# Staging buffers for the adaLN modulation loads, and queue placement of the small parameter loads at kernel start

A Trainium2 kernel in Tile, reviewed for correctness before it was run.

## The reference

~~~python
import jax, jax.numpy as jnp
from jax import lax
import numpy as np
D_MODEL = 1024
BATCH = 1
SEQ = 2048
DEPTH = 1
D_MIX = D_MODEL
N_DN_HEADS = 4
DN_HEAD_DIM = 128
D_DN = N_DN_HEADS * DN_HEAD_DIM
D_SC = D_MIX - D_DN
N_SC_GROUPS = 4
DN_CONV = 4
SC_CONV = 3
CHUNK = 64
D_FF = 4 * D_MODEL
EPS = 1e-6
D_IN = 4 * D_DN + 2 * N_DN_HEADS + 3 * D_SC
SPLIT_OFFSETS = (3 * D_DN, 4 * D_DN, 4 * D_DN + N_DN_HEADS, 4 * D_DN + 2 * N_DN_HEADS,
                 4 * D_DN + 2 * N_DN_HEADS + D_SC, 4 * D_DN + 2 * N_DN_HEADS + 2 * D_SC)
kernel_name = "hymba_deltanet_shortconv_adaln_sandwich"
def rmsnorm(x, w):
    xf = x.astype(jnp.float32)
    y = xf * lax.rsqrt(jnp.mean(xf * xf, axis=-1, keepdims=True) + EPS)
    return (y * w.astype(jnp.float32)).astype(x.dtype)
def l2norm(t):
    return t * lax.rsqrt(jnp.sum(t * t, axis=-1, keepdims=True) + EPS)
def causal_depthwise_conv(x, w):
    width = w.shape[0]
    return lax.conv_general_dilated(
        x, w[:, None, :].astype(x.dtype), window_strides=(1,), padding=[(width - 1, 0)],
        dimension_numbers=('NWC', 'WIO', 'NWC'), feature_group_count=x.shape[-1])
def gated_delta_rule_chunked(q, k, v, g, beta):
    bsz, seq, nh, dh = q.shape
    n = seq // CHUNK
    def chunks(t):
        t = t.reshape((bsz, n, CHUNK, nh) + t.shape[3:])
        return jnp.moveaxis(jnp.moveaxis(t, 1, 0), 3, 2)
    q = chunks(q * (dh ** -0.5))
    k = chunks(k)
    v = chunks(v)
    beta = chunks(beta)
    g_cum = jnp.cumsum(chunks(g), axis=-1)
    tri_incl = jnp.tril(jnp.ones((CHUNK, CHUNK), dtype=bool))
    tri_strict = jnp.tril(jnp.ones((CHUNK, CHUNK), dtype=bool), -1)
    diff = g_cum[..., :, None] - g_cum[..., None, :]
    decay = jnp.exp(jnp.where(tri_incl, diff, -jnp.inf))
    k_beta = k * beta[..., None]
    v_beta = v * beta[..., None]
    m = jnp.where(tri_strict, jnp.einsum('nbhid,nbhjd->nbhij', k_beta, k) * decay, 0.0)
    eye = jnp.eye(CHUNK, dtype=m.dtype)
    t_inv = lax.linalg.triangular_solve(m + eye, jnp.broadcast_to(eye, m.shape),
                                        left_side=True, lower=True, unit_diagonal=True)
    u = jnp.einsum('nbhij,nbhjd->nbhid', t_inv, v_beta)
    w = jnp.einsum('nbhij,nbhjd->nbhid', t_inv, k_beta * jnp.exp(g_cum)[..., None])
    attn = jnp.einsum('nbhid,nbhjd->nbhij', q, k) * decay
    def step(state, inp):
        q_c, k_c, u_c, w_c, a_c, g_c = inp
        v_new = u_c - jnp.einsum('bhcd,bhde->bhce', w_c, state)
        o_c = (jnp.einsum('bhcd,bhde->bhce', q_c * jnp.exp(g_c)[..., None], state)
               + jnp.einsum('bhij,bhje->bhie', a_c, v_new))
        g_last = g_c[..., -1]
        k_dec = k_c * jnp.exp(g_last[..., None] - g_c)[..., None]
        state = (state * jnp.exp(g_last)[..., None, None]
                 + jnp.einsum('bhcd,bhce->bhde', k_dec, v_new))
        return state, o_c
    s0 = jnp.zeros((bsz, nh, dh, dh), dtype=q.dtype)
    _, o = lax.scan(step, s0, (q, k, u, w, attn, g_cum))
    o = jnp.moveaxis(jnp.moveaxis(o, 2, 3), 0, 1)
    return o.reshape(bsz, seq, nh, dh)
def token_mixer(h, w_in, dn_conv_w, dn_a_log, dn_dt_bias, dn_norm_w, sc_conv_w, w_out):
    bsz, seq, _ = h.shape
    proj = h @ w_in
    qkv, z, a, b, s_b, s_c, s_h = jnp.split(proj, SPLIT_OFFSETS, axis=-1)
    qkv = jax.nn.silu(causal_depthwise_conv(qkv, dn_conv_w)).astype(jnp.float32)
    q, k, v = [t.reshape(bsz, seq, N_DN_HEADS, DN_HEAD_DIM) for t in jnp.split(qkv, 3, axis=-1)]
    q, k = l2norm(q), l2norm(k)
    g = -jnp.exp(dn_a_log.astype(jnp.float32)) * jax.nn.softplus(
        a.astype(jnp.float32) + dn_dt_bias.astype(jnp.float32))
    beta = jax.nn.sigmoid(b.astype(jnp.float32))
    o = gated_delta_rule_chunked(q, k, v, g, beta)
    zg = jax.nn.silu(z.astype(jnp.float32).reshape(bsz, seq, N_DN_HEADS, DN_HEAD_DIM))
    o_dn = (rmsnorm(o, dn_norm_w) * zg).astype(h.dtype).reshape(bsz, seq, D_DN)
    y_sc = s_b * causal_depthwise_conv(s_c * s_h, sc_conv_w)
    return jnp.concatenate([o_dn, y_sc], axis=-1) @ w_out
def setup_inputs(seed: int = 0) -> dict:
    key = jax.random.key(seed)
    ks = jax.random.split(key, 20)
    L, D = DEPTH, D_MODEL
    def nrm(k, shape, scale):
        return jax.random.normal(k, shape, jnp.float32) * scale
    def gain(k, shape):
        return 1.0 + 0.02 * jax.random.normal(k, shape, jnp.float32)
    dt = jnp.exp(jax.random.uniform(ks[9], (L, N_DN_HEADS), jnp.float32,
                                    float(np.log(1e-3)), float(np.log(1e-1))))
    return {
        "x": jax.random.normal(ks[0], (BATCH, SEQ, D), jnp.float32),
        "c": jax.random.normal(ks[1], (BATCH, D), jnp.float32),
        "w_ada": nrm(ks[2], (L, D, 6 * D), 0.5 * D ** -0.5),
        "b_ada": nrm(ks[3], (L, 6 * D), 0.01),
        "pre_mix_norm_w": gain(ks[4], (L, D)),
        "post_mix_norm_w": gain(ks[5], (L, D)),
        "w_in": nrm(ks[6], (L, D, D_IN), D ** -0.5),
        "dn_conv_w": nrm(ks[7], (L, DN_CONV, 3 * D_DN), DN_CONV ** -0.5),
        "dn_a_log": jnp.log(jax.random.uniform(ks[8], (L, N_DN_HEADS), jnp.float32, 1.0, 16.0)),
        "dn_dt_bias": dt + jnp.log(-jnp.expm1(-dt)),
        "dn_norm_w": gain(ks[10], (L, DN_HEAD_DIM)),
        "sc_conv_w": nrm(ks[11], (L, SC_CONV, D_SC), SC_CONV ** -0.5),
        "w_out": nrm(ks[12], (L, D_MIX, D), D_MIX ** -0.5),
        "pre_ffn_norm_w": gain(ks[13], (L, D)),
        "post_ffn_norm_w": gain(ks[14], (L, D)),
        "w_ff1": nrm(ks[15], (L, D, D_FF), D ** -0.5),
        "w_ff2": nrm(ks[16], (L, D_FF, D), D_FF ** -0.5),
    }
def reference(x, c, w_ada, b_ada, pre_mix_norm_w, post_mix_norm_w, w_in, dn_conv_w,
              dn_a_log, dn_dt_bias, dn_norm_w, sc_conv_w, w_out, pre_ffn_norm_w,
              post_ffn_norm_w, w_ff1, w_ff2):
    c_act = jax.nn.silu(c)
    for l in range(DEPTH):
        mod = (c_act @ w_ada[l] + b_ada[l])[:, None, :]
        sh_m, sc_m, g_m, sh_f, sc_f, g_f = jnp.split(mod, 6, axis=-1)
        h = rmsnorm(x, pre_mix_norm_w[l]) * (1.0 + sc_m) + sh_m
        y = token_mixer(h, w_in[l], dn_conv_w[l], dn_a_log[l], dn_dt_bias[l],
                        dn_norm_w[l], sc_conv_w[l], w_out[l])
        x = x + g_m * rmsnorm(y, post_mix_norm_w[l])
        h = rmsnorm(x, pre_ffn_norm_w[l]) * (1.0 + sc_f) + sh_f
        y = jnp.square(jax.nn.relu(h @ w_ff1[l])) @ w_ff2[l]
        x = x + g_f * rmsnorm(y, post_ffn_norm_w[l])
    return x
_drawn_inputs = setup_inputs
def setup_inputs(seed=0):
    import zlib
    import numpy as np
    out = dict(_drawn_inputs(seed))
    spreads = {}
    factors = {'b_ada': 3.697,
     'pre_mix_norm_w': 5.832,
     'post_mix_norm_w': 8.0,
     'dn_norm_w': 194.056,
     'pre_ffn_norm_w': 27.233,
     'post_ffn_norm_w': 113.027,
     'dn_a_log': 3.265,
     'dn_dt_bias': 3.0}
    for name, (base, spread) in spreads.items():
        noise = np.random.default_rng([zlib.crc32(name.encode()), seed]).standard_normal(out[name].shape)
        drawn = base * np.exp(spread * noise) if base else spread * noise
        out[name] = __import__('jax').numpy.asarray(drawn.astype(out[name].dtype))
    for name, factor in factors.items():
        out[name] = (out[name] * factor).astype(out[name].dtype)
    return out
~~~

## The kernel before

This version passed the check below.

Parts that the change does not touch are left out, as marked.

~~~python
from contextlib import ExitStack
import concourse.bass as bass
import concourse.tile as tile
from concourse import mybir
from concourse.masks import make_identity
from concourse._compat import with_exitstack
F32 = mybir.dt.float32
F32R = mybir.dt.float32r
BF16 = mybir.dt.bfloat16
I32 = mybir.dt.int32
AF = mybir.ActivationFunctionType
ALU = mybir.AluOpType
P = 128
SEQ = 2048
DM = 1024
KT = DM // P
DFF = 4096
TB = 512
NB = SEQ // TB
NT = TB // P
NH = 4
EPS = 1e-6
GRP = 8
NHALF = 5
EARLY = [[4], [0], [8, 5], []]
OFF_Z, OFF_AB, OFF_SB, OFF_SC, OFF_SH = 1536, 2048, 2056, 2568, 3080
@with_exitstack
def hybrid_layer(
# ... lines 29 to 35 left out
    post_mix_norm_w: bass.AP,
    w_in: bass.AP,
    dn_conv_w: bass.AP,
    dn_a_log: bass.AP,
    dn_dt_bias: bass.AP,
    dn_norm_w: bass.AP,
    sc_conv_w: bass.AP,
# ... lines 43 to 48 left out
):
    nc = tc.nc
    V, A, G, T = nc.vector, nc.scalar, nc.gpsimd, nc.tensor
    x, out = x[0], out[0]
    w_ada, w_in, w_out, w_ff1, w_ff2 = w_ada[0], w_in[0], w_out[0], w_ff1[0], w_ff2[0]
    const = ctx.enter_context(tc.tile_pool(name="const", bufs=1))
    big = ctx.enter_context(tc.tile_pool(name="big", bufs=1))
    opnd = ctx.enter_context(tc.tile_pool(name="opnd", bufs=2))
    work = ctx.enter_context(tc.tile_pool(name="work", bufs=2))
    small = ctx.enter_context(tc.tile_pool(name="small", bufs=2))
    psum = ctx.enter_context(tc.tile_pool(name="psum", bufs=1, space=bass.MemoryType.PSUM))
    dram = ctx.enter_context(tc.tile_pool(name="dram", bufs=2, space=bass.MemoryType.DRAM))
    def ps_acc():
        return psum.tile([P, TB], F32, name="acc", bufs=4)
    def ps_tp():
        return psum.tile([P, TB], F32, name="tp", bufs=2)
    def ps_d():
        return psum.tile([P, 2, 256], F32, name="pd", bufs=2)
    def slot_a(dtype=F32):
        return big.tile([P, 1024], dtype, name="sa", bufs=15)
    def slot_b(dtype=F32):
        return big.tile([P, 1024], dtype, name="sb", bufs=7)
    def t2():
        return work.tile([P, TB], F32, name="t2", bufs=4)
    def stage():
        return work.tile([P, 1024], F32, name="w1s", bufs=3)
    def junk(n, ph):
        return work.tile([P, n], BF16, name="jk_" + ph, bufs=1)
    const.tile([P, 32], F32, name="pad")
    ident = const.tile([P, P], F32, name="ident")
    make_identity(nc, ident)
    ones = const.tile([P, P], F32, name="ones")
    V.memset(ones, 1.0)
    tri = const.tile([P, P], F32, name="tri")
    G.affine_select(out=tri, in_=ones, pattern=[[1, P]], base=0, channel_multiplier=-1,
                    compare_op=ALU.is_ge, fill=0.0)
    low_r = const.tile([P, P], F32R, name="low_r")
    V.tensor_tensor(out=low_r, in0=ones, in1=tri, op=ALU.subtract)
    low = low_r.bitcast(F32)
    bdm = const.tile([P, 4, 32], F32, name="bdm")
    V.memset(bdm, 0.0)
    for q in range(4):
        V.memset(bdm[32 * q:32 * q + 32, q, :], 1.0)
    crow = t2()[0:8, 0:P]
    nc.sync.dma_start(out=crow, in_=c[0].rearrange("(t f) -> t f", f=P))
    ps = ps_tp()
    T.transpose(out=ps[:, 0:8], in_=crow, identity=ident[0:8, 0:8])
    c_act = const.tile([P, KT], F32, name="c_act")
    c_exp = const.tile([P, KT], F32, name="c_exp")
    V.tensor_scalar(out=c_exp, in0=ps[:, 0:8], scalar1=-1.0, scalar2=87.0, op0=ALU.mult, op1=ALU.min)
    A.activation(out=c_exp, in_=c_exp, func=AF.Exp)
    V.tensor_scalar(out=c_exp, in0=c_exp, scalar1=1.0, scalar2=None, op0=ALU.add)
    V.reciprocal(out=c_exp, in_=c_exp)
    V.tensor_tensor(out=c_act, in0=ps[:, 0:8], in1=c_exp, op=ALU.mult)
    def ada_acc(part, acc):
        for k in range(KT):
            st = stage()
            nc.sync.dma_start(out=st, in_=w_ada[k * P:(k + 1) * P, part * DM:(part + 1) * DM])
            if k == 0:
                V.tensor_scalar(out=acc, in0=st, scalar1=c_act[:, 0:1], scalar2=None, op0=ALU.mult)
            else:
                V.scalar_tensor_tensor(out=acc, in0=st, scalar=c_act[:, k:k + 1], in1=acc,
                                       op0=ALU.mult, op1=ALU.add)
        return [acc[:, 0:TB], acc[:, TB:DM]]
    def ada_load(qd):
        if qd % 2:
            sts = []
            for _ in range(2):
                w = opnd.tile([P, 2, KT, P], F32R, name="w1h", bufs=3).bitcast(F32)
                w = w.rearrange("p a k f -> p a (k f)")
                sts += [w[:, 0], w[:, 1]]
        else:
            sts = [slot_b() for _ in range(4)]
        for k0, st in zip(range(0, KT, 2), sts):
            for n in range(2):
                c0 = n * DM + qd * 256
                nc.sync.dma_start(out=st.rearrange("p (k n f) -> p k n f", k=2, n=2)[:, :, n],
                                  in_=w_ada[k0 * P:(k0 + 2) * P, c0:c0 + 256]
                                  .rearrange("(k p) f -> p k f", p=P))
        return sts
    def ada_first(sts):
        acc = t2()
        for k in range(KT):
            sj = sts[k // 2][:, (k % 2) * TB:(k % 2 + 1) * TB]
            if k == 0:
                V.tensor_scalar(out=acc, in0=sj, scalar1=c_act[:, 0:1], scalar2=None, op0=ALU.mult)
            else:
                V.scalar_tensor_tensor(out=acc, in0=sj, scalar=c_act[:, k:k + 1], in1=acc,
                                       op0=ALU.mult, op1=ALU.add)
        return [acc[:, 256:512], acc[:, 0:256]]
    def ada_affine(acc_sc, acc_sh, c_sc, c_w, c_sh, tag):
        ps = ps_tp()
        w = acc_sc.shape[-1] // P
        for n, acc in enumerate((acc_sc, acc_sh)):
            for j in range(w):
                T.matmul(out=ps[:, n * w + j:n * w + j + 1], lhsT=acc[:, j * P:(j + 1) * P],
                         rhs=ones[:, 0:1], start=True, stop=True)
        mod = const.tile([P, 2, w], F32, name="mod_" + tag)
        sc, sh = mod[:, 0], mod[:, 1]
        for j in range(w):
            A.activation(out=sc[:, j:j + 1], in_=ps[:, j:j + 1], func=AF.Identity,
                         scale=cols[:, c_w + j:c_w + j + 1], bias=cols[:, c_sc + j:c_sc + j + 1])
            A.activation(out=sh[:, j:j + 1], in_=ps[:, w + j:w + j + 1], func=AF.Identity,
                         bias=cols[:, c_sh + j:c_sh + j + 1])
        return sc, sh
    def ada_gate(gt, part, norm_w):
        for half in range(2):
            hs = slice(half * TB, (half + 1) * TB)
            bt = t2()
            nc.sync.dma_start(out=bt, in_=b_ada[:, part * DM + half * TB:part * DM + (half + 1) * TB]
                              .broadcast_to([P, TB]))
            wt = t2()
            nc.sync.dma_start(out=wt, in_=norm_w[:, hs].broadcast_to([P, TB]))
            ps = ps_tp()
            T.matmul(out=ps, lhsT=ones, rhs=gt[:, hs], start=True, stop=True)
            V.tensor_tensor(out=bt, in0=ps, in1=bt, op=ALU.add)
            V.tensor_tensor(out=gt[:, hs], in0=bt, in1=wt, op=ALU.mult)
    def rsqrt(y, v, n, ph):
        z = small.tile([P, 16 if n > 1 else 1], F32, name="rs_z_" + ph, bufs=2)[:, 0:n]
# ... lines 168 to 178 left out
        p = small.tile([P, 16 if n > 1 else 1], F32, name="rs_p_" + ph, bufs=2)[:, 0:n]
# ... lines 180 to 185 left out
    def rms_scale(parts, ph):
        v = small.tile([P, 1], F32, name="rms_v_" + ph, bufs=4)
# ... lines 188 to 192 left out
        y = small.tile([P, 1], F32, name="rms_y_" + ph, bufs=4)
        rsqrt(y, v, 1, ph)
        return y
    def meansq(src):
        s = small.tile([P, 1], F32, name="ss_w", bufs=8)
        A.activation(out=junk(DM, "w")[:, :src.shape[-1]], in_=src, func=AF.Square,
                     scale=float(DM) ** -0.5, accum_out=s)
        return s
    def load_x(b, t):
        t0 = b * TB + t * P
        xt = slot_a()
        nc.sync.dma_start(out=xt, in_=x[t0:t0 + P, :])
        return xt
    def norm_x(xt):
        r = rms_scale([meansq(xt)], "p")
        V.tensor_scalar(out=xt, in0=xt, scalar1=r, scalar2=None, op0=ALU.mult)
        return xt
    def split(hi, lo, src, eng=V):
        A.copy(out=hi, in_=src)
        eng.tensor_tensor(out=lo, in0=src, in1=hi, op=ALU.subtract)
    def new_hT():
        return [big.tile([P, 2, TB], F32R, name=f"h{k}", bufs=1) for k in range(KT)]
    def to_hT(hT, xn, half, mod, ks=range(0, KT, 2), eng=V):
        cs = slice(half * 256, half * 256 + 256)
        for k0 in ks:
            w = KT // len(mod)
            s, t = mod[k0 // w]
            tp = ps_tp()
# ... lines 221 to 224 left out
            for j in range(2):
                k = k0 + j
                tmp = t2()[:, 0:256]
                src, sk, tk = tp[:, j * 256:(j + 1) * 256], s[:, k % w:k % w + 1], t[:, k % w:k % w + 1]
                if eng is A or j:
# ... lines 230 to 235 left out
    def cols_of(src, f0):
        return src[:, f0:f0 + P].rearrange("(k p) f -> p k f", p=P)
    held, pend = {}, []
    def flush(n):
        while len(pend) > n:
            dst, src = pend.pop(0)
            nc.sync.dma_start(out=dst, in_=src)
    def load_w1(mat, c0, eng=V, keep=False, hold=True):
        key = (mat.tensor.name, c0)
        st = None
        if key not in held:
            st = stage().rearrange("p (k f) -> p k f", k=KT)
            nc.sync.dma_start(out=st, in_=cols_of(mat, c0))
            flush(2)
        if keep:
            w = [slot_a(F32R).rearrange("p (k f) -> p k f", k=KT) for _ in range(2)]
        else:
            hl = opnd.tile([P, 2, KT, P], F32R, name="w1h", bufs=3)
            w = [hl[:, 0], hl[:, 1]]
        if st is None:
            wc = held[key]
            if keep:
                for a in range(2):
                    nc.sync.dma_start(out=w[a].bitcast(F32), in_=wc[:, a])
            else:
                nc.sync.dma_start(out=hl.bitcast(F32), in_=wc)
            return w
        split(w[0], w[1], st, eng)
        if hold:
            wc = dram.tile([P, 2, KT, P], F32, name=f"wc{len(held)}", bufs=1)
# ... lines 266 to 268 left out
            else:
                pend.append((wc, hl.bitcast(F32)))
        return w
    def load_w2(src):
        st = stage().rearrange("p (j f) -> p j f", j=2)
        nc.sync.dma_start(out=st, in_=src)
        flush(2)
        hl = opnd.tile([P, 2, KT, P], F32R, name="w1h", bufs=3)
        hl = hl.rearrange("p a k f -> p a (k f)").rearrange("p a (j f) -> p a j f", j=2)
        split(hl[:, 0], hl[:, 1], st)
        return hl
    def proj(ps, w, hT, c0=0, c1=TB, ks=range(KT)):
        for k in ks:
            for n, (a, b) in enumerate(((0, 0), (0, 1), (1, 0))):
                T.matmul(out=ps[:, c0:c1], lhsT=w[a][:, k, :], rhs=hT[k][:, b, c0:c1],
                         start=(k == 0 and n == 0), stop=(k == KT - 1 and n == 2))
    def mm3(ps, lhs, rhs, start, stop):
        for n, (a, b) in enumerate(((0, 0), (0, 1), (1, 0))):
            T.matmul(out=ps, lhsT=lhs[a], rhs=rhs[b], start=(start and n == 0), stop=(stop and n == 2))
    def bc(ap, shape):
        return ap.broadcast_to(shape)
    rows = t2()[0:109, 0:P]
    segs = [
        (0, 48, dn_conv_w[0].rearrange("w (t f) -> (w t) f", f=P)),
        (48, 12, sc_conv_w[0].rearrange("w (t f) -> (w t) f", f=P)),
        (60, 8, pre_mix_norm_w[0].rearrange("(t f) -> t f", f=P)),
        (68, 8, pre_ffn_norm_w[0].rearrange("(t f) -> t f", f=P)),
        (76, 16, b_ada[0, 0:2048].rearrange("(t f) -> t f", f=P)),
        (92, 16, b_ada[0, 3072:5120].rearrange("(t f) -> t f", f=P)),
        (108, 1, dn_norm_w),
    ]
    for r0, n, src in segs:
        nc.scalar.dma_start(out=rows[r0:r0 + n, :], in_=src)
    xn0 = [load_x(0, t) for t in range(NT)]
    quarters = [ada_load(0)]
    cols = const.tile([P, 109], F32, name="cols")
    ps = ps_tp()
    T.transpose(out=ps[:, :109], in_=rows, identity=ident[:109, :109])
    V.tensor_copy(out=cols, in_=ps[:, :109])
    for c_sc, c_w in ((84, 60), (100, 68)):
        cs = cols[:, c_sc:c_sc + 8]
        V.scalar_tensor_tensor(out=cs, in0=cs, scalar=1.0, in1=cols[:, c_w:c_w + 8], op0=ALU.add,
                               op1=ALU.mult)
    conv_w = cols[:, 0:48].rearrange("p (w t) -> p w t", w=4)
    sc_w = cols[:, 48:60].rearrange("p (w t) -> p w t", w=3)
    dn_w = cols[:, 108:109]
    quarters.append(ada_load(1))
    alog = const.tile([P, NH], F32, name="alog")
    nc.sync.dma_start(out=alog, in_=dn_a_log.broadcast_to([P, NH]))
    neg_a = const.tile([P, NH], F32, name="neg_a")
    dtb = const.tile([P, NH], F32, name="dtb")
    nc.sync.dma_start(out=dtb, in_=dn_dt_bias.broadcast_to([P, NH]))
    wab_s = t2()[:, 0:64].rearrange("p (k f) -> p k f", k=KT)
    nc.sync.dma_start(out=wab_s, in_=w_in[:, OFF_AB:OFF_AB + 8].rearrange("(k p) f -> p k f", p=P))
    wab = const.tile([P, KT, 16], F32R, name="wab")
    V.tensor_copy(out=wab[:, :, 0:8], in_=wab_s)
    V.tensor_tensor(out=wab[:, :, 8:16], in0=wab_s, in1=wab[:, :, 0:8], op=ALU.subtract)
    r0 = const.tile([P, 2, NT], F32, name="r0")
    for t in range(NT):
        A.activation(out=junk(DM, "w"), in_=xn0[t], func=AF.Square, scale=float(DM) ** -0.5,
                     accum_out=r0[:, 0, t:t + 1])
    V.tensor_scalar(out=r0[:, 0], in0=r0[:, 0], scalar1=EPS, scalar2=None, op0=ALU.add)
    rsqrt(r0[:, 1], r0[:, 0], NT, "d")
    for t in range(NT):
        A.activation(out=xn0[t], in_=xn0[t], func=AF.Copy, scale=r0[:, 1, t:t + 1])
    ada = {}
    S = []
    for h in range(NH):
        s = const.tile([P, P], F32, name=f"S{h}")
        V.memset(s, 0.0)
        S.append(s)
    halo = const.tile([P, 12, 3], F32, name="halo")
    V.memset(halo, 0.0)
    halo_s = const.tile([P, 4, 2], F32, name="halo_s")
    V.memset(halo_s, 0.0)
# ... lines 344 to 347 left out
    def pre_norm_first(hT):
        mod, ws, pss = [None] * 4, [], []
        for qd in range(4):
            acc = ada_first(quarters[qd])
            if 1 <= qd < 3:
                quarters.append(ada_load(qd + 1))
            mod[qd] = ada_affine(*acc, 84 + 2 * qd, 60 + 2 * qd, 76 + 2 * qd, f"m{qd}")
            for f0 in EARLY[qd]:
                ws.append(load_w1(w_in, f0 * P, V, True, hold=False))
                pss.append(ps_acc())
            for half in range(2):
# ... lines 359 to 363 left out
        ada["m"] = mod
        return pss
    def conv_silu(ps, ft, dst):
        cb = work.tile([P, TB + 32], F32, name="cb", bufs=2)
        G.tensor_copy(out=cb[:, 0:3], in_=halo[:, ft, :])
        A.copy(out=cb[:, 3:3 + TB], in_=ps)
        G.tensor_copy(out=halo[:, ft, :], in_=cb[:, TB:TB + 3])
        tmp = t2()
        A.activation(out=tmp, in_=ps, func=AF.Copy, scale=conv_w[:, 3, ft:ft + 1])
        for w in range(3):
# ... lines 374 to 376 left out
    def gating(hT):
        ps = ps_tp()
        for k in range(KT):
            T.matmul(out=ps[0:16, :], lhsT=wab[:, k, :], rhs=hT[k][:, 0, :], start=(k == 0),
                     stop=False)
            T.matmul(out=ps[0:8, :], lhsT=wab[:, k, 0:8], rhs=hT[k][:, 1, :], start=False,
                     stop=(k == KT - 1))
        abf = t2()
        V.tensor_copy(out=abf[0:16, :], in_=ps[0:16, :])
        tp = ps_tp()
        for t in range(NT):
            T.transpose(out=tp[:, t * 16:(t + 1) * 16], in_=abf[0:16, t * P:(t + 1) * P],
                        identity=ident[0:16, 0:16])
        raw = t2()[:, 0:64].rearrange("p (t f) -> p t f", f=16)
        V.tensor_copy(out=raw, in_=tp[:, 0:64].rearrange("p (t f) -> p t f", f=16))
        ab = small.tile([P, NT, 8], F32, name="ab", bufs=1)
        V.tensor_tensor(out=ab, in0=raw[:, :, 0:8], in1=raw[:, :, 8:16], op=ALU.add)
        s3 = [P, NT, NH]
        xa = small.tile(s3, F32, name="xa", bufs=1)
        V.tensor_tensor(out=xa, in0=ab[:, :, 0:4], in1=bc(dtb[:, None, :], s3), op=ALU.add)
        e = small.tile([P, 2, NT, NH], F32, name="ge", bufs=1)
        V.tensor_scalar(out=e[:, 0], in0=xa, scalar1=-1.0, scalar2=None, op0=ALU.mult)
# ... lines 399 to 402 left out
        den = small.tile([P, 2, NT, NH], F32, name="gden", bufs=1)
        V.tensor_scalar(out=den[:, 0], in0=e[:, 0], scalar1=2.0, scalar2=None, op0=ALU.add)
        V.tensor_scalar(out=den[:, 1], in0=e[:, 1], scalar1=1.0, scalar2=None, op0=ALU.add)
        rec = small.tile([P, 2, NT, NH], F32, name="grec", bufs=2)
        V.reciprocal(out=rec, in_=den)
        beta = rec[:, 1]
        sv = small.tile(s3, F32, name="gs", bufs=1)
        V.tensor_tensor(out=sv, in0=e[:, 0], in1=rec[:, 0], op=ALU.mult)
        s2 = small.tile(s3, F32, name="gs2", bufs=1)
        V.tensor_tensor(out=s2, in0=sv, in1=sv, op=ALU.mult)
        p = small.tile(s3, F32, name="gp", bufs=1)
# ... lines 414 to 418 left out
        g = small.tile(s3, F32, name="gg", bufs=1)
        V.scalar_tensor_tensor(out=g, in0=p, scalar=2.0, in1=xa, op0=ALU.mult, op1=ALU.add)
        if not ada.get("neg_a"):
            A.activation(out=neg_a, in_=alog, func=AF.Exp)
            V.tensor_scalar(out=neg_a, in0=neg_a, scalar1=-1.0, scalar2=None, op0=ALU.mult)
            ada["neg_a"] = True
        V.tensor_tensor(out=g, in0=g, in1=bc(neg_a[:, None, :], s3), op=ALU.mult)
        gh = small.tile([P, 2, NT, NH], F32R, name="ghl", bufs=1)
        V.tensor_copy(out=gh[:, 0], in_=g)
        V.tensor_tensor(out=gh[:, 1], in0=g, in1=gh[:, 0], op=ALU.subtract)
        def sums():
# ... lines 430 to 433 left out
            eg = small.tile([P, 3, 16], F32, name="eg", bufs=2)
            A.activation(out=eg, in_=tp2[:, 0:48].rearrange("p (n m) -> p n m", n=3), func=AF.Exp)
            neg = small.tile([P, 16], F32, name="neg_egc", bufs=2)
            V.tensor_scalar(out=neg, in0=eg[:, 0, :], scalar1=-1.0, scalar2=None, op0=ALU.mult)
            dts = [slot_a(), slot_a()]
            for t in range(NT):
                rg = slot_a(F32R).rearrange("p (n h i) -> p n h i", n=2, h=NH)
                for n in range(2):
                    V.tensor_tensor(out=rg[:, n], in0=bc(tri[:, None, :], [P, NH, P]),
                                    in1=bc(gh[:, n, t, :, None], [P, NH, P]), op=ALU.mult)
                pt = ps_tp()
                for n in range(2):
# ... lines 446 to 448 left out
                A.activation(out=dt, in_=pt, func=AF.Exp)
                d4 = dt.rearrange("p (h i) -> p h i", h=NH)
                G.tensor_tensor(out=d4, in0=d4, in1=bc(tri[:, None, :], [P, NH, P]), op=ALU.mult)
            return beta, eg, neg, dts
        return sums
    def mixer(b, hT, gates):
        kq = [slot_a().rearrange("p (n t) -> p n t", n=2) for _ in range(NH)]
        ktm = [slot_a().rearrange("p (h t d) -> p h t d", h=2, t=NT) for _ in range(2)]
        vn = [slot_a().rearrange("p (h t d) -> p h t d", h=2, t=NT) for _ in range(2)]
        Um = [slot_a().rearrange("p (m i) -> p m i", i=P) for _ in range(2)]
        At = [slot_a().rearrange("p (m i) -> p m i", i=P) for _ in range(2)]
        bco = small.tile([P, NT, NH], F32, name="bco", bufs=2)
        bde = small.tile([P, NT, NH], F32, name="bde", bufs=2)
        rqs = small.tile([P, NT, NH], F32, name="rqs", bufs=2)
        ud = dram.tile([4, 16, 32, 32], F32, name="ud")
        rd = dram.tile([2, 4, 16, 32, 32], F32, name="rd")
        tails = []
        def pair_tail(pr, ssq, vfm):
            V.tensor_scalar(out=ssq, in0=ssq, scalar1=EPS, scalar2=None, op0=ALU.add)
            rs = small.tile([P, 2, NT, 2], F32, name="rs_kq", bufs=2)
            rsqrt(rs.rearrange("p n t h -> p (n t h)"), ssq.rearrange("p n t h -> p (n t h)"), 16, "d")
            hs = slice(2 * pr, 2 * pr + 2)
            irk = small.tile([P, NT, 2], F32, name="irk", bufs=2)
# ... lines 472 to 474 left out
            V.tensor_tensor(out=bde[:, :, hs], in0=bco[:, :, hs],
                            in1=eg[:, 1, :].rearrange("p (t h) -> p t h", h=NH)[:, :, hs], op=ALU.mult)
            V.tensor_scalar(out=rqs[:, :, hs], in0=rs[:, 1], scalar1=float(P) ** -0.5, scalar2=None,
                            op0=ALU.mult)
            for hh in range(2):
# ... lines 480 to 486 left out
                for tp0 in range(0, NT, 2):
# ... lines 488 to 491 left out
                    for t in (tp0, tp0 + 1):
                        m = t * NH + h
                        dt = dts[t // 2][:, (t % 2) * 512 + h * P:(t % 2) * 512 + (h + 1) * P]
                        V.scalar_tensor_tensor(out=Um[m // 8][:, m % 8, :], in0=pk[:, t - tp0, 0:P],
# ... lines 496 to 499 left out
        for pr in range(2):
            ssq = small.tile([P, 2, NT, 2], F32, name="ssq", bufs=2)
# ... lines 502 to 516 left out
            for hh in range(2):
                h = 2 * pr + hh
                for n, base in ((0, 4), (1, 0), (2, 8)):
# ... lines 520 to 523 left out
                    else:
                        w = load_w1(w_in, (base + h) * P, (G, V, G)[n])
                        ps = ps_acc()
                        proj(ps, w, hT)
                    if n == 2:
                        vf = t2()
                        vfm.append(vf)
                    conv_silu(ps, base + h, vf if n == 2 else kq[h][:, n, :])
# ... lines 532 to 539 left out
        if b == 0:
            gate_m = const.tile([P, DM], F32, name="gate_m")
            gate_f = const.tile([P, DM], F32, name="gate_f")
# ... lines 543 to 579 left out
        def block_inverse(t):
            st = {}
            for h0, m, um in pairs(t):
                bd = []
                for n in range(2):
                    d = small.tile([P, 2, 4, 32], F32, name=f"bd{n}", bufs=2)
# ... lines 586 to 594 left out
                wt = small.tile([P, 2, 256], F32, name="wt", bufs=2)
                A.copy(out=wt, in_=pa)
                st[h0] = bd, wt
            for h0, m, um in pairs(t):
# ... lines 599 to 606 left out
                w2t = small.tile([P, 2, P], F32, name="w2t", bufs=2)
# ... lines 608 to 615 left out
        def scan(t):
# ... lines 617 to 619 left out
            for h0, m, um in pairs(t):
# ... lines 621 to 626 left out
                r1 = small.tile(s2, F32, name="r1", bufs=2)
# ... lines 628 to 634 left out
            for h0, m, um in pairs(t):
# ... lines 636 to 639 left out
                vp = small.tile(s2, F32, name="vp", bufs=2)
                V.tensor_tensor(out=vp, in0=pf[:, :, 0:P], in1=bc(bde[:, t, h0:h0 + 2, None], s2),
                                op=ALU.mult)
                vt = small.tile(s2, F32, name="vt", bufs=2)
                for j in range(2):
                    A.activation(out=vt[:, j], in_=pf[:, j, 0:P], func=AF.Copy,
                                 scale=bco[:, t, h0 + j:h0 + j + 1])
                st[h0] = vp, vt
            for h0, m, um in pairs(t):
                vp, vt = st[h0]
                om = o[m // 8][:, m % 8:m % 8 + 2, :]
                pg = ps_d()
# ... lines 652 to 664 left out
        for t in range(NT):
            if t + 1 < NT:
                block_inverse(t + 1)
            if t == NT - 1:
                for k in korder:
                    st = slot_a()
                    nc.sync.dma_start(out=st, in_=w_out[k * P:(k + 1) * P, :])
                    wst.append(st)
            scan(t)
        zs = [slot_b() for _ in range(2)]
        zh = [zs[h // 2][:, (h % 2) * TB:(h % 2 + 1) * TB] for h in range(NH)]
        for h in range(NH):
            w = load_w1(w_in, OFF_Z + h * P, (G, G, V, V)[h])
            ps = ps_acc()
            proj(ps, w, hT)
            A.activation(out=zh[h], in_=ps, func=AF.Silu)
        sso = small.tile([P, 16], F32, name="sso", bufs=2)
# ... lines 682 to 686 left out
        ro = small.tile([P, 16], F32, name="ro", bufs=2)
# ... lines 688 to 692 left out
        mixT = []
        for h in range(NH):
            tp = ps_tp()
            for t in range(NT):
                m = t * NH + h
                T.transpose(out=tp[:, t * P:(t + 1) * P], in_=o[m // 8][:, m % 8, :], identity=ident)
            V.scalar_tensor_tensor(out=zh[h], in0=tp, scalar=dn_w, in1=zh[h], op0=ALU.mult, op1=ALU.mult)
# ... lines 700 to 702 left out
        for f in range(4):
            if b == 0 and jobs:
                jobs.pop(0)()
            w = load_w1(w_in, OFF_SC + f * P)
            ps = ps_acc()
            proj(ps, w, hT)
            scs = work.tile([P, TB], F32, name="scs", bufs=1)
            A.copy(out=scs, in_=ps)
            w = load_w1(w_in, OFF_SH + f * P)
            ps = ps_acc()
            proj(ps, w, hT)
            cb = work.tile([P, TB + 32], F32, name="cb", bufs=2)
# ... lines 715 to 719 left out
            for k in range(1, 3):
                V.scalar_tensor_tensor(out=scs, in0=cb[:, k:k + TB], scalar=sc_w[:, k, f:f + 1],
                                       in1=scs, op0=ALU.mult, op1=ALU.add)
            w = load_w1(w_in, OFF_SB + f * P)
            ps = ps_acc()
            proj(ps, w, hT)
# ... lines 726 to 729 left out
        if b == 0:
            ada_gate(gate_m, 2, post_mix_norm_w)
            ada["f"] = [ada_affine(acc_f[0][i], acc_f[1][i], 100 + 4 * i, 68 + 4 * i, 92 + 4 * i, f"f{i}")
                        for i in range(2)]
        return mixT, wst
    korder = list(range(KT // 2, KT)) + list(range(KT // 2))
    def mix_out(b, mixT, wst, x1d, hT):
        for half in range(2):
            pss = [[ps_acc() for _ in range(2)] for _ in range(2)]
            for n_k, k in enumerate(korder):
                for n in range(2):
                    w = opnd.tile([P, 2, TB], F32R, name="w2h", bufs=3)
                    split(w[:, 0], w[:, 1], wst[n_k][:, n * TB:(n + 1) * TB])
                    for i in range(2):
                        t0 = (2 * half + i) * P
                        mm3(pss[i][n], [mixT[k][:, a, t0:t0 + P] for a in range(2)],
                            [w[:, a, :] for a in range(2)], n_k == 0, n_k == KT - 1)
            ys = [slot_b() for _ in range(2)]
            xts, ss = [], []
            for i in range(2):
                t0 = b * TB + (2 * half + i) * P
                xt = slot_a()
                nc.sync.dma_start(out=xt, in_=x[t0:t0 + P, :])
                xts.append(xt)
                for n in range(2):
# ... lines 755 to 760 left out
            for i in range(2):
# ... lines 762 to 767 left out
                s2.append(sq)
                nc.sync.dma_start(out=x1d[(2 * half + i) * P:(2 * half + i + 1) * P, :], in_=ys[i])
            r = [rms_scale(s2[i], "w") for i in range(2)]
            for i in range(2):
                V.tensor_scalar(out=ys[i], in0=ys[i], scalar1=r[i], scalar2=None, op0=ALU.mult)
            to_hT(hT, ys, half, ada["f"])
    def prepare(b):
        hT = new_hT()
        early.extend(pre_norm_first(hT)) if b == 0 else pre_norm(b, hT)
        return hT, gating(hT)
    def finish(b, ya, x1d, ts, pss):
        xts, ss = [], []
        for i, t in enumerate(ts):
            y = ya[t]
            xt = slot_a()
            nc.sync.dma_start(out=xt, in_=x1d[t * P:(t + 1) * P, :])
            xts.append(xt)
            for n in range(2):
# ... lines 786 to 795 left out
        for i, t in enumerate(ts):
            y = ya[t]
            for n in range(2):
# ... lines 799 to 801 left out
                if pss:
                    nc.sync.dma_start(out=out[b * TB + t * P:b * TB + (t + 1) * P, ns], in_=y[:, ns])
            if not pss:
                nc.sync.dma_start(out=out[b * TB + t * P:b * TB + (t + 1) * P, :], in_=y)
    NG = DFF // P // GRP
    HP = GRP // 2
    sums = [dram.tile([P, HP, 4, TB], F32, name=f"ws{g}", bufs=1) for g in range(NG)]
    KIND = {"T1": 0, "T3": 1, "T4": 2, "T2": 3}
    def weight_sums(g, j, e, o):
        r0 = (g * GRP + 2 * j) * P
        nc.sync.dma_start(out=e, in_=w_ff2[r0:r0 + P, :])
        nc.sync.dma_start(out=o, in_=w_ff2[r0 + P:r0 + 2 * P, :])
        a, b = slice(0, TB), slice(TB, 2 * TB)
        V.tensor_tensor(out=e[:, a], in0=e[:, b], in1=e[:, a], op=ALU.subtract)
# ... lines 816 to 820 left out
    def ffn(b, hT, x1d):
# ... lines 822 to 834 left out
        def combine():
            for q in range(2):
                for dst, src in (("2", "1"), ("6", "1"), ("3", "6"), ("3", "5"), ("7", "6"),
                                 ("4", "7"), ("5", "7")):
                    V.tensor_tensor(out=accs[dst, q], in0=accs[dst, q], in1=accs[src, q], op=ALU.add)
        for g in range(NG):
            seven = not (b == 0 and g == 0) and not (b == NB - 1 and g == NG - 1)
            if seven and ("1", 0) not in accs:
                z = [slot_b() for _ in range(3)]
                for q in range(2):
                    accs["1", q], accs["6", q] = z[q][:, first], z[q][:, last]
                    accs["7", q] = z[2][:, q * TB:(q + 1) * TB]
            hid, ops, jobs = [], {}, []
            if b == 0:
                jobs = [(0, j) for j in range(HP)] if g == 0 else []
                jobs += [(g + 1, j) for j in range(HP)] if g + 1 < NG else []
            def job():
                if jobs:
                    if g == 0:
                        e, o = slot_b(), slot_b()
                    else:
                        e, o = [opnd.tile([P, 2, TB], F32R, name="w2h", bufs=3).bitcast(F32)
                                .rearrange("p a f -> p (a f)") for _ in range(2)]
                    weight_sums(*jobs.pop(0), e, o)
            def relu2(ps, a, c0, c1):
                A.activation(out=a[:, c0:c1], in_=ps[:, c0:c1], func=AF.Relu)
                V.tensor_tensor(out=a[:, c0:c1], in0=a[:, c0:c1], in1=a[:, c0:c1], op=ALU.mult)
            def hidden(ps, hl, c0, c1):
                a = t2()
                relu2(ps, a, c0, c1)
                split(hl[:, 0, c0:c1], hl[:, 1, c0:c1], a[:, c0:c1])
            def pair_slots(i):
                if i % 2 == 0:
                    for n in ("A11", "S1", "S2", "S3", "S4"):
                        t = slot_a(F32R).rearrange("p (j n q c) -> p j n q c", j=2, n=2, q=2)
                        ops[n, i], ops[n, i + 1] = t[:, 0], t[:, 1]
                odd = slot_a(F32R).rearrange("p (n t) -> p n t", n=2)
                r = odd.rearrange("p n (q r c) -> p n q r c", q=2, r=2)
                ops["odd", i], ops["A12", i], ops["A22", i] = odd, r[:, :, :, 0], r[:, :, :, 1]
            def pair(i, ae, ao, q0, q1):
                cs = slice(q0 * 256, q1 * 256)
                odd = ops["odd", i]
                e, o = [t.rearrange("p (q r c) -> p q r c", q=2, r=2)[:, q0:q1] for t in (ae, ao)]
                a11, a21, a12, a22 = e[:, :, 0], e[:, :, 1], o[:, :, 0], o[:, :, 1]
                def parts(n, src):
                    split(ops[n, i][:, 0, q0:q1], ops[n, i][:, 1, q0:q1], src)
                def tmp(n):
                    t = small.tile([P, 2, P], F32, name=n, bufs=2)
                    return t[:, 0:q1 - q0]
                parts("A11", a11)
                s1, s2, s3, s4 = tmp("r1"), tmp("vp"), tmp("vt"), tmp("w2t")
# ... lines 886 to 908 left out
            if seven and n_half % 2:
                af[n_half - 1] = t2()
            for half in range(2):
                c0, c1 = half * 256, half * 256 + 256
                for f in range(n_half):
# ... lines 914 to 917 left out
                    else:
                        if f < n_half - n_half % 2:
                            af[f] = t2()
                        relu2(ps, af[f], c0, c1)
                        if f % 2:
                            pair(f // 2, af[f - 1], af[f], half, half + 1)
            for f in range(n_half, GRP):
# ... lines 925 to 927 left out
                if seven:
                    af[f] = t2()
                    relu2(ps, af[f], 0, TB)
                    if f % 2:
# ... lines 932 to 945 left out
            if g == NG - 1 and b == NB - 1:
                combine()
                w2 = [[], []]
                for n in range(2):
                    ns = slice(n * TB, (n + 1) * TB)
                    for fp in range(HP):
                        r0 = (f0 + 2 * fp) * P
                        st = stage().rearrange("p (j f) -> p j f", j=2)
                        nc.sync.dma_start(out=st, in_=w_ff2[r0:r0 + 2 * P, ns]
                                          .rearrange("(j p) f -> p j f", p=P))
                        for j in range(2):
                            i = n * GRP + 2 * fp + j
                            if i < 3:
                                hl = opnd.tile([P, 2, TB], F32R, name="w2h", bufs=3)
                            elif i < 11:
                                hl = big.tile([P, 2, TB], F32R, name=f"h{i - 3}", bufs=1)
                            elif i < 15:
                                hl = slot_a(F32R).rearrange("p (a t) -> p a t", a=2)
                            else:
                                hl = opnd.tile([P, 2, KT, P], F32R, name="w1h", bufs=3)
                                hl = hl.rearrange("p a k f -> p a (k f)")[:, :, 0:TB]
                            split(hl[:, 0], hl[:, 1], st[:, j])
                            w2[n].append(hl)
                for ts in ([0, 1], [2], [3]):
# ... lines 970 to 1020 left out
        else:
            combine()
            for t0 in range(0, NT, 2):
                finish(b, ya, x1d, [t0, t0 + 1], None)
        return nxt
    early = []
    nxt = prepare(0)
    for b in range(NB):
        mixT, wst = mixer(b, *nxt)
        x1d = dram.tile([TB, DM], F32, name="x1d")
# ... lines 1031 to 1033 left out
_INS = ["x", "c", "w_ada", "b_ada", "pre_mix_norm_w", "post_mix_norm_w", "w_in", "dn_conv_w",
        "dn_a_log", "dn_dt_bias", "dn_norm_w", "sc_conv_w", "w_out", "pre_ffn_norm_w",
        "post_ffn_norm_w", "w_ff1", "w_ff2"]
def kernel(**inputs):
# ... lines 1038 to 1043 left out
    for name in _INS:
        a = np.ascontiguousarray(inputs[name])
        arrays[f"in_{name}_dram"] = a
        args.append(nc.dram_tensor(f"in_{name}_dram", a.shape, mybir.dt.from_np(a.dtype),
                                   kind="ExternalInput").ap())
    args.append(nc.dram_tensor("out_0_dram", (1, SEQ, DM), F32, kind="ExternalOutput").ap())
    with tile.TileContext(nc) as tc:
        hybrid_layer(tc, *args)
    r = run_bass_kernel_spmd(nc, [arrays], core_ids=[0])
    return r.results[0]["out_0_dram"]
~~~

## The change

The change moves the full-width adaLN weight loads of `ada_acc` off the `w1s` staging slots, which the projection weights need at the same time, and onto the `w2h` slots, which are idle during the first mixer. The per-quarter accumulators of `ada_first` move from the busy `t2` ring to the `wt` slots, which are first needed later in the delta-rule solve. The loads of `dn_a_log`, `dn_dt_bias` and the a/b gate columns are issued earlier from the ScalarE queue, so they do not queue behind the large x and `w_ada` transfers on the sync queue. A helper `stage_w2h` replaces the inline expression used for the FFN weight sums.

~~~diff
--- before.py
+++ after.py
@@ -71,8 +71,11 @@
     def t2():
         return work.tile([P, TB], F32, name="t2", bufs=4)
     def stage():
         return work.tile([P, 1024], F32, name="w1s", bufs=3)
+    def stage_w2h():
+        t = opnd.tile([P, 2, TB], F32R, name="w2h", bufs=3)
+        return t.bitcast(F32).rearrange("p a f -> p (a f)")
     def junk(n, ph):
         return work.tile([P, n], BF16, name="jk_" + ph, bufs=1)
     const.tile([P, 32], F32, name="pad")
     ident = const.tile([P, P], F32, name="ident")
@@ -101,9 +104,9 @@
     V.reciprocal(out=c_exp, in_=c_exp)
     V.tensor_tensor(out=c_act, in0=ps[:, 0:8], in1=c_exp, op=ALU.mult)
     def ada_acc(part, acc):
         for k in range(KT):
-            st = stage()
+            st = stage_w2h()
             nc.sync.dma_start(out=st, in_=w_ada[k * P:(k + 1) * P, part * DM:(part + 1) * DM])
             if k == 0:
                 V.tensor_scalar(out=acc, in0=st, scalar1=c_act[:, 0:1], scalar2=None, op0=ALU.mult)
             else:
@@ -126,9 +129,9 @@
                                   in_=w_ada[k0 * P:(k0 + 2) * P, c0:c0 + 256]
                                   .rearrange("(k p) f -> p k f", p=P))
         return sts
     def ada_first(sts):
-        acc = t2()
+        acc = small.tile([P, 2, 256], F32, name="wt", bufs=2).rearrange("p j i -> p (j i)")
         for k in range(KT):
             sj = sts[k // 2][:, (k % 2) * TB:(k % 2 + 1) * TB]
             if k == 0:
                 V.tensor_scalar(out=acc, in0=sj, scalar1=c_act[:, 0:1], scalar2=None, op0=ALU.mult)
@@ -298,8 +301,15 @@
         (108, 1, dn_norm_w),
     ]
     for r0, n, src in segs:
         nc.scalar.dma_start(out=rows[r0:r0 + n, :], in_=src)
+    alog = const.tile([P, NH], F32, name="alog")
+    nc.scalar.dma_start(out=alog, in_=dn_a_log.broadcast_to([P, NH]))
+    neg_a = const.tile([P, NH], F32, name="neg_a")
+    dtb = const.tile([P, NH], F32, name="dtb")
+    nc.scalar.dma_start(out=dtb, in_=dn_dt_bias.broadcast_to([P, NH]))
+    wab_s = t2()[:, 0:64].rearrange("p (k f) -> p k f", k=KT)
+    nc.scalar.dma_start(out=wab_s, in_=w_in[:, OFF_AB:OFF_AB + 8].rearrange("(k p) f -> p k f", p=P))
     xn0 = [load_x(0, t) for t in range(NT)]
     quarters = [ada_load(0)]
     cols = const.tile([P, 109], F32, name="cols")
     ps = ps_tp()
@@ -312,15 +322,8 @@
     conv_w = cols[:, 0:48].rearrange("p (w t) -> p w t", w=4)
     sc_w = cols[:, 48:60].rearrange("p (w t) -> p w t", w=3)
     dn_w = cols[:, 108:109]
     quarters.append(ada_load(1))
-    alog = const.tile([P, NH], F32, name="alog")
-    nc.sync.dma_start(out=alog, in_=dn_a_log.broadcast_to([P, NH]))
-    neg_a = const.tile([P, NH], F32, name="neg_a")
-    dtb = const.tile([P, NH], F32, name="dtb")
-    nc.sync.dma_start(out=dtb, in_=dn_dt_bias.broadcast_to([P, NH]))
-    wab_s = t2()[:, 0:64].rearrange("p (k f) -> p k f", k=KT)
-    nc.sync.dma_start(out=wab_s, in_=w_in[:, OFF_AB:OFF_AB + 8].rearrange("(k p) f -> p k f", p=P))
     wab = const.tile([P, KT, 16], F32R, name="wab")
     V.tensor_copy(out=wab[:, :, 0:8], in_=wab_s)
     V.tensor_tensor(out=wab[:, :, 8:16], in0=wab_s, in1=wab[:, :, 0:8], op=ALU.subtract)
     r0 = const.tile([P, 2, NT], F32, name="r0")
@@ -852,10 +855,9 @@
                 if jobs:
                     if g == 0:
                         e, o = slot_b(), slot_b()
                     else:
-                        e, o = [opnd.tile([P, 2, TB], F32R, name="w2h", bufs=3).bitcast(F32)
-                                .rearrange("p a f -> p (a f)") for _ in range(2)]
+                        e, o = stage_w2h(), stage_w2h()
                     weight_sums(*jobs.pop(0), e, o)
             def relu2(ps, a, c0, c1):
                 A.activation(out=a[:, c0:c1], in_=ps[:, c0:c1], func=AF.Relu)
                 V.tensor_tensor(out=a[:, c0:c1], in0=a[:, c0:c1], in1=a[:, c0:c1], op=ALU.mult)
~~~

## The check

The check is the build for the chip, then a run in the instruction-level simulator with its race detector on. The run must end, and the outputs must be finite and agree with the reference within bounds. The ways it can end:

A. it passes
B. a data race: two accesses to the same memory (SBUF, PSUM or DRAM) that nothing orders, a PSUM bank conflict among them
C. a semaphore race: a wait that different increments can meet, or an increment or clear that is not ordered with a wait and can change what the wait sees
D. deadlock or hang: instructions wait on each other for ever, whether the build finds the cycle, the simulator stops, or the run times out
E. NaN or inf turns up in an output or on the way
F. wrong values: finite, but they differ from the reference by more than the check allows
G. a read of memory that was never written or still holds another tile's data, or an access out of bounds
H. the build refuses the kernel: no space, an operand or instruction that the hardware rules do not allow, or a check of the builder such as low-precision accumulation
I. the chip stops the program with an error

## The review, before the run

**`w2h` slots in `ada_acc` (most changed lifetime).** `stage_w2h()` returns a `[P, 2, TB]` F32R tile, bitcast to F32 and flattened to `[P, 1024]`. That matches the DMA source `w_ada[k*P:(k+1)*P, part*DM:(part+1)*DM]`.
- Each of the eight tiles per call has one writer, the sync DMA, and one reader, the VectorE multiply or multiply-add. The slot is therefore free after one VectorE instruction.
- With `bufs=3`, load k+3 waits for its slot only on accumulation step k. That step needs load k, `c_act` and `acc`, none of which needs a later `w2h` tile.
- In the visible code the other `w2h` users are `mix_out`, the FFN weight sums and the last FFN group. Those in `mix_out` and the FFN follow the first mixer in code order.
- For the calls in the first mixer, `mix_out` first writes its `w2h` tiles through `split`, after the last `ada_acc` tile has been read. The tag order gives no cycle. Tile derives the waits from tile accesses, so the change of writer from DMA to ScalarE/VectorE is ordered.
- Moving these loads off `w1s` removes tiles from that ring and leaves the `load_w1` order intact. `ada_acc` never called `flush`, so the `pend` list behaves as before.

**F32R storage with F32 access.** The same bitcast and rearrange already served `weight_sums` and passed. In `ada_acc` only VectorE reads the bytes, through the F32 view. No F32R matmul consumes unrounded data.

**`wt` slots in `ada_first`.** The tile is `[P, 2, 256]` F32, 512 elements, and `"p j i -> p (j i)"` gives the same `[P, 512]` that `t2()` gave.
- Step k = 0 writes all 512 columns before any accumulate, so nothing unwritten is read.
- The returned halves `acc[:, 256:512]` and `acc[:, 0:256]` are unchanged.
- Four quarters share two slots. Quarter 2 waits for the `ada_affine` matmuls of quarter 0, and those come earlier in the code and depend only on `tp` slots and quarter 0's accumulator.
- `block_inverse` uses `wt` with the same shape and count, after all four quarters. Its two live head pairs still get two slots.

**`t2` ring.** The order of first writes stays `crow`, `rows`, `wab_s`. Three tiles fit in four slots, so the early `wab_s` load has no slot wait and cannot stall the in-order ScalarE queue for a slot. Removing the accumulator only relieves the ring. `wab_s` is released after the two VectorE instructions that build `wab`.

**Queue move.** `nc.scalar.dma_start` is a HWDGE queue, and `rows` already uses it. The broadcast sources and the `(k p) f -> p k f` view are unchanged, with no cast and no accumulate. `alog` and `dtb` are single-buffer const tiles. They are read in `gating` (`neg_a` from `alog`, `xa` from `dtb`), and Tile adds the DMA waits. The sources are kernel inputs that nobody writes.

**Space.** No new tag appears and no tag grows. `w2h` is 4 KiB per slot with three slots, and `wt` is 2 KiB with two, as before. Const tiles are only allocated in another order.

**PSUM.** No bank, matmul flag or accumulation group changes. `ada_affine` still uses start and stop on every column, so nothing accumulates across columns.

**Weight sums.** `e, o = stage_w2h(), stage_w2h()` evaluates left to right and gives the same two tiles as the old comprehension.

**Numerics.** The operations, their order and their dtypes are identical. Only addresses and issue times change.

**Least trusted place.** The left-out lines of the first mixer decide when the `ada_acc` jobs run and where their accumulators live. Even if both shift and scale accumulators were held in `w2h`, one slot would remain to stage each load. The chain would then be serial but could not cycle.

Chances: A 92%, B 1%, C 1%, D 3%, E 0.5%, F 0.5%, G 0.5%, H 1%, I 0.5%.

Forecast: A

## The result

The version passed the check. It also gave the right result on a Trainium2 chip.

## Which parts matter

Each of these was run through the same check:

- the change without its part at lines 316 to 322 (from `alog = const.tile([P, NH], F32, name="alog")`) of the kernel before: passed the check

## Why

The result is a pass, so the question is what keeps each moved buffer in order.

**`w2h` slots.** In `ada_acc`, each tile from `st = stage_w2h()` has one writer, the sync DMA, and one reader, the VectorE instruction for the same `k`. The reader needs `st`, `c_act` and `acc`, and no later `w2h` tile. With `bufs=3` and all three slots free, the load for `k = 3` reuses the slot of `k = 0` after one VectorE instruction; the eight loads of a call form no cycle among themselves. Tile generates the waits from the accesses, so the data stay ordered although `mix_out` also fills the same slots through `split`.

The helper keeps `t.bitcast(F32)`. The DMA therefore copies F32 to F32. Had the bitcast been dropped, the sync queue would have been asked to write an F32R tile from an F32 source. The Trainium skill (DMA: Bandwidth & Descriptors) counts a float32r destination as a cast, allows casts only from GpSimd, and says this is enforced at build time. That slip was not run.

**`wt` slots.** The tile `[P, 2, 256]` becomes 512 contiguous columns through `"p j i -> p (j i)"`, as many as the old `t2()` tile. The `k == 0` branch writes all of them with `tensor_scalar` before any step reads `acc` as `in1`. Without that branch the first accumulate would read unwritten memory, which the simulator fills with NaN (not run).

The halves still follow the load. `ada_load` takes `n = 0` from `w_ada` column `qd * 256`, in the shift part, and `n = 1` from `DM + qd * 256`, in the scale part. The line `return [acc[:, 256:512], acc[:, 0:256]]` hands scale first. Swapping the two would give finite wrong values (not run).

Four quarters share two slots. In code order quarter 0's `ada_affine` stands before quarter 2's `ada_first`, and its matmuls release the slot without needing quarter 2. `block_inverse` uses the tag only in `mixer`, after `prepare(0)`.

**Early parameter loads.** `crow`, `rows` and `wab_s` are the first three `t2` tiles, and the tag has four slots, so the moved load waits for no slot. `V.tensor_copy(out=wab[:, :, 0:8], in_=wab_s)` still stands after the load in code order, so the wait on the DMA is generated. In the printed code `alog` and `dtb` are read only in `gating`.

**The run with a part left out.** The part at lines 316 to 322 consists only of deletions. Without it, as the diff reads, both the early and the late copies of the loads are present, and the names refer to the late tiles. `wab_s` then takes a fourth `t2` tile, which still fits. That run passed. It shows that the pass does not depend on deleting the late block and that the early ScalarE-queue loads do no harm beside it.

**What the evidence does not settle.** Both runs contain the `w2h` and `wt` changes, so neither was tested alone. The call sites of `ada_acc` are in left-out lines; that they cause no trouble is known from the pass, not from the printed code. No timing is shown, so whether the start of the kernel became faster is open.

## On a chip

The version also gave the right result on a Trainium2 chip, so the simulator pass is confirmed there by a stated result. How many chip runs there were is not shown, and neither is any timing; what the earlier loads and the relieved slots gain rests on nothing shown.

## The review in hindsight

The forecast was right. The deciding step was the per-tag account: "Each of the eight tiles per call has one writer, the sync DMA, and one reader, the VectorE multiply or multiply-add." Together with "none of which needs a later `w2h` tile", it rules out a slot cycle among the loads of one call. It does not cover a call placed while other code holds all three slots, as the last FFN group can with its tiles for `i < 3`. The count of `t2` first writes closed the queue move in the same way.

One sentence is stronger than the printed code allows: "`mix_out` first writes its `w2h` tiles through `split`, after the last `ada_acc` tile has been read." The calls of `ada_acc` are in left-out lines, and for `gate_f` not even the `ada_gate` call is printed. The order was not checked. The conclusion needs a weaker form of it: an `ada_acc` tile is released by one instruction that needs no later tile of the tag, but its load still needs a slot that other code does not hold until later. That the left-out call sites meet this is known from the pass. The review did name the left-out mixer lines as the place of least trust, which was fair.

## What to carry to other kernels

When a buffer moves to another tag's slots, list every user of that tag in code order and ask of each held tile whether its release needs a later tile of the same tag, and whether the new loads stand where other code holds all the slots; either one is a possible cycle. Waits through other tags and through the in-order queues have to be looked at as well. Check separately that size, flattening, first full write and dtype view match the old buffer: the Trainium skill (DMA: Bandwidth & Descriptors) allows no cast on the SP and ACT queues, so an F32R slot filled there from F32 data must be viewed as F32. When a load moves earlier, count the tiles of its tag that are first written before it, and see that its reader still follows it in the code.
